# A change to a kernel

A Trainium2 kernel in raw Bass for eight cores. Each change is traced through the code before it is run; then its result is given, and at the end why.

## The inputs

From the reference program:

~~~python
D_MODEL = 1024
BATCH = 8
SEQ = 2048
DEPTH = 4
GRID_W = 64
HEAD_DIM = 64
N_Q_HEADS = 8
N_KV_HEADS = 2
Q_GROUP = N_Q_HEADS // N_KV_HEADS
ATTN_DIM = N_Q_HEADS * HEAD_DIM
KV_DIM = N_KV_HEADS * HEAD_DIM
Q_BLOCK = 128
ROPE_THETA = 10000.0
ROPE_AXIS_DIM = HEAD_DIM // 2
CONV_HEADS = 8
CONV_DIM = CONV_HEADS * HEAD_DIM
IN_DIM = ATTN_DIM + 2 * KV_DIM + 3 * CONV_DIM
MIX_DIM = ATTN_DIM + CONV_DIM
POOL_WINDOWS = (2, 4, 8, 16)
POOL_GROUP = D_MODEL // len(POOL_WINDOWS)
D_FF = 2816
N_EVEN = (DEPTH + 1) // 2
N_ODD = DEPTH // 2
RMS_EPS = 1e-6
kernel_name = "hybrid_attn_shortconv_pool_convffn_encoder"
def setup_inputs(seed: int = 0) -> dict:
    key = jax.random.key(seed)
    ks = jax.random.split(key, 12)
    f32 = jnp.float32
    x = jax.random.normal(ks[0], (BATCH, SEQ, D_MODEL), f32)
    norm_g = 1.0 + 0.05 * jax.random.normal(ks[1], (DEPTH, 4, D_MODEL), f32)
    mix_w_in = jax.random.normal(ks[2], (N_EVEN, D_MODEL, IN_DIM), f32) * D_MODEL ** -0.5
    q_norm_g = 1.0 + 0.05 * jax.random.normal(ks[3], (N_EVEN, HEAD_DIM), f32)
    k_norm_g = 1.0 + 0.05 * jax.random.normal(ks[4], (N_EVEN, HEAD_DIM), f32)
    sconv_w = jax.random.normal(ks[5], (N_EVEN, 3, CONV_DIM), f32) * 3 ** -0.5
    mix_w_out = jax.random.normal(ks[6], (N_EVEN, MIX_DIM, D_MODEL), f32) * MIX_DIM ** -0.5
    pool_w = jax.random.normal(ks[7], (N_ODD, len(POOL_WINDOWS), POOL_GROUP, POOL_GROUP), f32) * POOL_GROUP ** -0.5
    pool_scale = 1.0 + 0.1 * jax.random.normal(ks[8], (N_ODD, D_MODEL), f32)
    ffn_w_up = jax.random.normal(ks[9], (DEPTH, D_MODEL, 2 * D_FF), f32) * D_MODEL ** -0.5
    ffn_conv_w = jax.random.normal(ks[10], (DEPTH, 3, 2 * D_FF), f32) * 3 ** -0.5
    ffn_w_down = jax.random.normal(ks[11], (DEPTH, D_FF, D_MODEL), f32) * D_FF ** -0.5
    return {"x": x, "norm_g": norm_g, "mix_w_in": mix_w_in, "q_norm_g": q_norm_g,
            "k_norm_g": k_norm_g, "sconv_w": sconv_w, "mix_w_out": mix_w_out,
            "pool_w": pool_w, "pool_scale": pool_scale, "ffn_w_up": ffn_w_up,
            "ffn_conv_w": ffn_conv_w, "ffn_w_down": ffn_w_down}
~~~

## The kernel

This version passes the check below. Parts that the changes do not touch are left out, as marked.

~~~python
import itertools
from contextlib import ExitStack
import numpy as np
import concourse.bass as bass
import concourse.mybir as mybir
from concourse.bass_utils import run_bass_kernel_spmd
F32 = mybir.dt.float32
BF16 = mybir.dt.bfloat16
AF = mybir.ActivationFunctionType
ALU = mybir.AluOpType
S = 2048
D = 1024
NCH = 8
DFF = 2816
NFC = 22
DEPTH = 4
# ... lines 17 to 19 left out
SB_END = 229344
GR = 32
PERM64 = np.array([(d + 16) if (d % 32) < 16 else (d - 16) for d in range(64)])
POOL_W = (2, 4, 8, 16)
# ... lines 24 to 27 left out
        self.off = {}
    def add(self, name, ncols):
        self.off[name] = self.n
# ... lines 31 to 47 left out
    for gi in range(4):
# ... lines 49 to 52 left out
PL = make_prm_layout()
def fm(vec, nchunk):
    return np.ascontiguousarray(vec.reshape(nchunk, 128).T)
def pack_prm(norm_g, q_norm_g, k_norm_g, sconv_w, pool_scale, ffn_conv_w):
    prm = np.zeros((128, PL.n), np.float32)
# ... lines 58 to 77 left out
    for o_ in range(2):
        o = PL.off[f"psc{o_}"]
        prm[:, o:o + 8] = fm(pool_scale[o_], 8)
    for gi in range(4):
# ... lines 82 to 113 left out
    for base in (768 + 512, 768 + 1024, 768):
# ... lines 115 to 122 left out
def pack_w_out(w):
    return np.ascontiguousarray(w.reshape(8, 128, 8, 128).transpose(2, 1, 0, 3).reshape(8, 128, 1024))
def pack_w_up(w):
    u = w[:, :DFF].reshape(8, 128, NFC, 128)
    g = w[:, DFF:].reshape(8, 128, NFC, 128)
# ... lines 128 to 134 stand in the diff
    __slots__ = ("ap", "space", "lo", "hi", "p0", "p1")
    def __init__(self, ap, space, lo, hi, p0, p1):
        self.ap, self.space, self.lo, self.hi, self.p0, self.p1 = ap, space, lo, hi, p0, p1
class Buf:
    def __init__(self, t, space, off, ncols, es):
        self.t, self.space, self.off, self.ncols, self.es = t, space, off, ncols, es
    def __call__(self, c0, c1, p0=0, p1=128):
# ... lines 142 to 179 left out
class Prog:
# ... lines 181 to 183 left out
        self.sb_top = SB_BASE
# ... lines 185 to 188 left out
        self.at = {"sb": [[set() for _ in range(nsb)] for _ in range(2)],
                   "ps": [[set() for _ in range(nps)] for _ in range(2)]}
# ... lines 191 to 194 left out
        self.bias = 0
    def alloc(self, ncols, dtype, name=None):
        es = 4 if dtype == F32 else 2
        nbytes = (ncols * es + 31) // 32 * 32
        off = self.sb_top
        self.sb_top += nbytes
        assert self.sb_top <= SB_END, f"SBUF overflow {self.sb_top}"
        self.nbuf += 1
        t = self.nc.alloc_sbuf_tensor_at(f"{name or 'b'}_{self.nbuf}", [128, ncols], dtype, offset=off)
        return Buf(t, "sb", off, ncols, es)
    def alloc_at(self, off, ncols, dtype, name=None):
        es = 4 if dtype == F32 else 2
        self.nbuf += 1
        t = self.nc.alloc_sbuf_tensor_at(f"{name or 'b'}_{self.nbuf}", [128, ncols], dtype, offset=off)
        return Buf(t, "sb", off, ncols, es)
# ... lines 210 to 223 left out
    def add(self, eng, fn, reads=(), writes=(), dma=None, cost=100.0, table=None):
# ... lines 225 to 232 left out
        op.eng = eng
# ... lines 234 to 365 left out
    def emit(self):
        nc = self.nc
        with ExitStack() as st:
# ... lines 369 to 377 left out
            for eng in by_eng:
                seen = {}
                for op in by_eng[eng]:
                    last = {}
                    for p in op.deps:
                        po = self.ops[p]
                        key = ("d", po.dsem) if po.is_dma else ("e", po.eng)
                        at = po.dval if po.is_dma else place[p]
# ... lines 386 to 400 left out
            def run(engname, e):
                for op, last in plan[engname]:
                    need = []
                    for key, (_, p) in last:
                        sem = dsem[key[1]] if key[0] == "d" else esem[key[1]]
                        need.append((sem, self.ops[p].sigval))
# ... lines 407 to 419 left out
            with nc.Block() as block:
                @block.tensor
                def _(e):
                    run("pe", e)
                @block.scalar
                def _(e):
                    run("act", e)
                @block.vector
                def _(e):
                    run("dve", e)
                @block.gpsimd
                def _(e):
                    run("pool", e)
                @block.sync
                def _(e):
# ... lines 435 to 439 left out
    return n
def act_ns(out, ptrs):
    return 110.0 + 90.0 * ptrs + 0.833 * width(out)
def dve_ns(out, psum):
# ... lines 444 to 449 stand in the diff
    def __call__(self, c0, c1, p0=0, p1=128):
        assert 0 <= c0 < c1 <= self.ncols
        return self.parent(self.base + c0, self.base + c1, p0, p1)
class DummyBuf:
    def __call__(self, c0, c1, p0=0, p1=128):
        return View(None, "sb", 0, 0, p0, p1)
class Builder:
    def __init__(self, layers, plan=None):
        self.layers = layers
# ... lines 459 to 462 left out
        P = Prog(nc)
        P.record = plan is None
        self.P = P
        dt = nc.dram_tensor
        self.d_x = dt("xT", [NCH, 128, S], F32, kind="ExternalInput").ap()
        self.d_prm = dt("prm", [128, PL.n], F32, kind="ExternalInput").ap()
        self.d_cos = dt("cosT", [128, S], F32, kind="ExternalInput").ap()
        self.d_sin = dt("sinT", [128, S], F32, kind="ExternalInput").ap()
        self.d_win = dt("w_in", [2, NIN, 128, 1024], F32, kind="ExternalInput").ap()
# ... lines 472 to 478 stand in the diff
        self.xT = P.alloc(NCH * S, F32, "xT")
        self.HW = S + 2
        self.hT = P.alloc(NCH * self.HW, BF16, "hT")
        self.prm = P.alloc(PL.n, F32, "prm")
# ... lines 483 to 506 stand in the diff
    def xt(self, c, t0, t1):
        return self.xT(c * S + t0, c * S + t1)
    def ht(self, c, t0, t1):
        return self.hT(c * self.HW + t0 + 1, c * self.HW + t1 + 1)
# ... lines 511 to 513 left out
    def mm(self, out, lhsT, rhs, start, stop, cost=None):
        self.P.add("pe", lambda e: e.matmul(out.ap, lhsT.ap, rhs.ap, start=start, stop=stop),
                   reads=[lhsT, rhs], writes=[out],
                   cost=max(60.0, 2.5 + width(out) / 2.4) if cost is None else cost)
    def act(self, out, in_, func, bias=None, scale=1.0):
        reads = [in_]
        kw = {}
        if bias is not None:
            reads.append(bias)
            kw["bias"] = bias.ap
        if isinstance(scale, View):
            reads.append(scale)
            kw["scale"] = scale.ap
        else:
            kw["scale"] = float(scale)
        op = self.P.add("act", lambda e: e.activation(out=out.ap, in_=in_.ap, func=func, **kw),
                   reads=reads, writes=[out], cost=act_ns(out, len(reads) - 1), table=TABLE.get(func))
        op.rank = op.idx + self.P.bias + self.act_bias
# ... lines 532 to 535 left out
    def tt(self, eng, out, in0, in1, op):
        self.P.add(eng, lambda e: e.tensor_tensor(out=out.ap, in0=in0.ap, in1=in1.ap, op=op),
                   reads=[in0, in1], writes=[out], cost=self.ew_ns(eng, out, (in0, in1)))
    def stt(self, eng, out, in0, scalar, in1, op0, op1):
        reads = [in0, in1]
        if isinstance(scalar, View):
            reads.append(scalar)
            sc = scalar.ap
        else:
            sc = float(scalar)
        self.P.add(eng, lambda e: e.scalar_tensor_tensor(out=out.ap, in0=in0.ap, scalar=sc, in1=in1.ap, op0=op0, op1=op1),
                   reads=reads, writes=[out], cost=self.ew_ns(eng, out, (in0, in1)) + 40.0)
    def ts(self, eng, out, in0, s1, op0, s2=None, op1=None):
        reads = [in0]
        a1 = s1
        if isinstance(s1, View):
            reads.append(s1)
            a1 = s1.ap
        a2 = s2
        if isinstance(s2, View):
            reads.append(s2)
            a2 = s2.ap
        if op1 is None:
            self.P.add(eng, lambda e: e.tensor_scalar(out=out.ap, in0=in0.ap, scalar1=a1, scalar2=None, op0=op0),
                       reads=reads, writes=[out], cost=self.ew_ns(eng, out, (in0,)))
        else:
            self.P.add(eng, lambda e: e.tensor_scalar(out=out.ap, in0=in0.ap, scalar1=a1, scalar2=a2, op0=op0, op1=op1),
                       reads=reads, writes=[out], cost=self.ew_ns(eng, out, (in0,)))
    def recip(self, out, in_):
        self.P.add("dve", lambda e: e.reciprocal(out=out.ap, in_=in_.ap), reads=[in_], writes=[out], cost=100.0 + 6.37 * width(out))
    def memset(self, eng, out, val):
        self.P.add(eng, lambda e: e.memset(out.ap, val), writes=[out])
    def copy(self, eng, out, in_):
        self.P.add(eng, lambda e: e.tensor_copy(out=out.ap, in_=in_.ap), reads=[in_], writes=[out],
                   cost=self.ew_ns(eng, out, (in_,)))
# ... lines 571 to 573 left out
                   cost=dve_ns(out, False) + 60.0)
    def dma_in(self, queue, out, src_ap, key):
        self.P.add(queue, lambda e: e.dma_start(out=out.ap, in_=src_ap), writes=[out], dma=key,
# ... lines 577 to 592 stand in the diff
    def w_get(self, src_fn, ncols):
        if self.plan is None:
            self.w_reqs.append((src_fn, ncols))
            return self.dummy
        i = self.w_next_get
        self.w_next_get += 1
        assert self.plan[i][1] == ncols
# ... lines 600 to 610 stand in the diff
        while self.w_next_issue < len(self.plan) and self.w_next_issue < self.w_next_get + self.W_AHEAD:
            j = self.w_next_issue
            src_fn, ncols = self.plan[j]
            size = ncols * 2
            lo = self.w_head
            if lo + size > self.WRING_BYTES:
                lo = 0
            hi = lo + size
# ... lines 619 to 623 left out
            buf = self.w_bufcache[key]
            semk = f"w{j % self.W_NSEM}"
            op = self.P.add("pool", (lambda sf, b, n: (lambda e: e.dma_start(out=b(0, n).ap, in_=sf())))(src_fn, buf, ncols),
                            writes=[buf(0, ncols)], dma=semk, cost=ncols * 128 * 2 / 130.0)
            prev = self.w_semlast.get(semk)
# ... lines 629 to 631 left out
            self.w_items[j] = (lo, hi, buf, op)
            self.w_head = hi
            self.w_next_issue += 1
# ... lines 635 to 642 stand in the diff
        self.memset("dve", self.ones(0, 128), 1.0)
        self.memset("dve", self.blk(0, 128), 0.0)
# ... lines 645 to 873 stand in the diff
        def nb():
            turn[0] += 1
            return turn[1][turn[0] % len(turn[1])]
# ... lines 877 to 880 left out
        def win_get(k):
            return self.w_get((lambda e_=e, k_=k: self.d_win[e_, k_]), 1024)
        def proj(bank, wsl, t0, n=512):
# ... lines 884 to 888 left out
        self.P.add("dve", lambda en: en.reduce_max(out=self.cst(2, 3).ap, in_=self.prm(oq, oq + 64).ap,
                                                   axis=mybir.AxisListType.X, apply_absolute_value=True),
                   reads=[self.prm(oq, oq + 64)], writes=[self.cst(2, 3)])
        self.P.add("dve", lambda en: en.reduce_max(out=self.cst(3, 4).ap, in_=self.prm(ok, ok + 64).ap,
                                                   axis=mybir.AxisListType.X, apply_absolute_value=True),
# ... lines 894 to 901 stand in the diff
            self.dma_in("sp", ct(0, 512), self.d_cos[:, t0:t0 + 512], "cos0")
            self.dma_in("sp", stb(0, 512), self.d_sin[:, t0:t0 + 512], "sin0")
        def rope(wsl, tt, gname, j):
# ... lines 905 to 918 stand in the diff
            self.tt("pool", t1(0, 512), t1(0, 512), t2(0, 512), ALU.add)
            if j is not None:
                self.tt("dve", qT(j * S + t0, j * S + t0 + 512), t1(0, 512), r(0, 512), ALU.mult)
# ... lines 922 to 926 left out
        def values(wv, tk):
            b = nb()
            for kc in range(NCH):
                self.mm(self.bank(b, 0, 128), self.ht(kc, tk * 128, tk * 128 + 128),
                        wv(kc * 128, kc * 128 + 128), kc == 0, kc == NCH - 1)
# ... lines 932 to 943 stand in the diff
            wgb = win_get(13 + c)
            for tt in range(4):
# ... lines 946 to 952 stand in the diff
            for tt in range(4):
# ... lines 954 to 965 stand in the diff
            for d in range(NCH):
                wsl = self.w_get((lambda e_=e, d_=d: self.d_wout[e_, d_]), 1024)
                b = ybanks[d % len(ybanks)]
# ... lines 969 to 976 stand in the diff
                    self.copy("dve", evv, self.bank(b))
                    self.tt("pool", sq(0, 512), evv, evv, ALU.mult)
                else:
                    self.act(sq(0, 512), self.bank(b), AF.Square)
                    self.act(evv, self.bank(b), AF.Copy, scale=gv)
                if pend is not None:
                    self.mm(self.bank(sbank), self.ones(0, 128), pend(0, 512), d == 1, False)
                    yield
# ... lines 985 to 991 stand in the diff
                if shadow:
                    self.stt("dve", evv, evv, self.pc(f"g{li}_1", d), r(0, 512), ALU.mult, ALU.mult)
                    self.tt("dve", xv, xv, evv, ALU.add)
                else:
# ... lines 996 to 1002 stand in the diff
                else:
# ... lines 1004 to 1029 stand in the diff
            yield from queries(2)
            have[0] = 2
            yield from conv(2)
# ... lines 1033 to 1035 left out
        def outs():
            while landed[0] < 1:
                yield
            yield from outproj(0, (6,), 7, True, evs[0])
        landed = [0]
        fill = itertools.chain(rest(), outs())
# ... lines 1042 to 1053 stand in the diff
            g = j // 2
            sb0 = (i % 2) * 2
            for hh in range(2):
                p0, p1 = hh * 64, hh * 64 + 64
# ... lines 1058 to 1060 left out
            pt = ptbig[i % 3]
# ... lines 1062 to 1064 left out
        def pv_step(i):
            j, qt, kc = steps[i]
            g = j // 2
            pt = ptbig[i % 3]
# ... lines 1069 to 1079 left out
        for i in range(len(steps) + 1):
            if i < len(steps):
                j, qt, kc = steps[i]
# ... lines 1083 to 1092 left out
            if i >= 1:
                P.bias = -4000
                pv_step(i - 1)
# ... lines 1096 to 1104 stand in the diff
def get_builder(layers):
    key = tuple(layers)
    if key not in _CACHE:
# ... lines 1108 to 1144 left out
~~~

## The check

Each version is built for the chip and then run in the instruction-level simulator with its race detector on. The run must end, and the outputs must be finite and agree with the reference within bounds. A version can fail by a data race, a semaphore race, a deadlock, NaN or inf, wrong values, a read of memory that it has not written, or a refusal by the build. The simulator fills memory that was never written with NaN and refuses most reads of bytes that still belong to an earlier tile. The race detector takes semaphore waits and drains, with what follows from them, as order. Queue order serves between TensorE's matmuls and transposes, except in the row-tile case below; on another engine it does not order a compute instruction's write after an earlier compute instruction's read, whatever the distance. It also counts as data races, when nothing orders them, two engines on one PSUM bank and 32-partition quadrant, reads included; two matmuls from different row tiles of one tiling mode into one bank and quadrant; and two Pool instructions in which different Q7 cores both read or both write the same 16 partitions, the cores being counted from each operand's start partition. A wait on an engine's compute instruction covers its earlier compute instructions. Most reads of SBUF or PSUM bytes last written under another tensor's name are refused, padding included.

## Change 1, to the kernel above

~~~diff
--- before.py
+++ after.py
@@ -128,7 +128,7 @@
     ug = np.stack([u, g], axis=3)
     return np.ascontiguousarray(ug.transpose(2, 1, 0, 3, 4).reshape(NFC, 128, 2048))
 def pack_w_dn(w):
-    return np.ascontiguousarray(w.reshape(NFC, 128, 1024))
+    return np.ascontiguousarray(w.reshape(2, 11, 128, 8, 128).transpose(3, 0, 2, 1, 4).reshape(16, 128, 1408))
 def pack_w_pool(w):
     return np.ascontiguousarray(w.reshape(4, 2, 128, 256).transpose(0, 2, 1, 3).reshape(4, 128, 512))
 class View:
@@ -444,6 +444,7 @@
     return (200.0 if psum else 160.0) + 1.042 * width(out)
 def pool_ns(out):
     return 120.0 + 2.33 * width(out)
+WMAX = 688
 class Sub:
     def __init__(self, parent, base, ncols):
         self.parent, self.base, self.ncols = parent, base, ncols
@@ -472,7 +473,7 @@
         self.d_wout = dt("w_out", [2, 8, 128, 1024], F32, kind="ExternalInput").ap()
         self.d_wpool = dt("w_pool", [2, 4, 128, 512], F32, kind="ExternalInput").ap()
         self.d_wup = dt("w_up", [DEPTH, NFC, 128, 2048], F32, kind="ExternalInput").ap()
-        self.d_wdn = dt("w_dn", [DEPTH, NFC, 128, 1024], F32, kind="ExternalInput").ap()
+        self.d_wdn = dt("w_dn", [DEPTH, 16, 128, 1408], F32, kind="ExternalInput").ap()
         self.d_y = dt("yT", [NCH, 128, S], F32, kind="ExternalOutput").ap()
         pst = nc.alloc_psum_tensor("ps", [128, 4096], F32)
         self.ps = Buf(pst, "ps", 0, 4096, 4)
@@ -483,24 +484,57 @@
         self.ones = P.alloc(128, BF16, "ones")
         self.blk = P.alloc(128, BF16, "blk")
         self.cst = P.alloc(8, F32, "cst")
-        self.sqbig = P.alloc(8 * 512, BF16, "sqb")
-        self.sqb = [Sub(self.sqbig, k * 512, 512) for k in range(8)]
-        self.sqi = 0
-        self.tmp = [P.alloc(512, F32, "tmp") for _ in range(8)]
+        self.pgt = P.alloc(8, F32, "pgt")
+        self.psw = P.alloc(8, F32, "psw")
+        self.hsave = P.alloc(64, F32, "hsave")
         self.w_init()
-        self.tmi = 0
-        self.phase_base = P.sb_top
+        o = P.sb_top
+        self.sq_off = o
+        o += 8192
+        self.tmp_off = o
+        o += 4 * 4 * WMAX + 2 * 4 * WMAX
+        self.act_off = o
+        o += 30720
+        self.ev_off = o
+        o += 8 * 4 * WMAX
+        self.mix_off = o
+        assert o + 8192 <= SB_END, o
+        self.sqr = [P.alloc_at(self.sq_off + k * 2 * WMAX, WMAX, BF16, "sq") for k in range(4)]
+        self.ugr = [P.alloc_at(self.tmp_off + k * 4 * WMAX, WMAX, F32, "ug") for k in range(4)]
+        self.nrr = [P.alloc_at(self.tmp_off + (4 + k) * 4 * WMAX, WMAX, F32, "nr") for k in range(2)]
+        self.evs = [P.alloc_at(self.ev_off + k * 4 * WMAX, WMAX, F32, "ev") for k in range(8)]
+        self.actb = P.alloc_at(self.act_off, NFC * WMAX, BF16, "act")
+        WB = WMAX + 16
+        off = self.mix_off
+        self.rb = P.alloc_at(off, 32 + WMAX, F32, "rb")
+        off += 2880
+        self.hb = [P.alloc_at(off + q * 8 * WB, WB, F32, "hb") for q in range(2)]
+        self.sm = [P.alloc_at(off + q * 8 * WB + 4 * WB, WB, F32, "sm") for q in range(2)]
+        assert off + 16 * WB <= SB_END
+        self.turn = {}
         self.uid = 0
         self.act_bias = 0
+        self.store_out = False
+        self.out_ops = []
+        self.side = None
+        self.light = False
+        self.ev_free = NCH
         self.build()
+    def nxt(self, name, of):
+        k = self.turn.get(name, -1) + 1
+        self.turn[name] = k
+        return of[k % len(of)]
+    def unit(self, u, h, off=0):
+        ap = self.ps.t[0:128, u * 1024:(u + 1) * 1024].rearrange("p (a c) -> p a c", a=2)[:, :, off:off + h]
+        return View(ap, "ps", u * 4096, u * 4096 + 4096, 0, 128)
+    def two(self, v):
+        return View(v.ap.rearrange("p (a c) -> p a c", a=2), v.space, v.lo, v.hi, v.p0, v.p1)
+    def pair(self, u, n, buf):
+        if n <= 512:
+            return self.bank(2 * u, 0, n), buf(0, n)
+        return self.unit(u, n // 2), self.two(buf(0, n))
     def bank(self, b, c0=0, c1=512, p0=0, p1=128):
         return self.ps(b * 512 + c0, b * 512 + c1, p0, p1)
-    def nsq(self):
-        self.sqi = (self.sqi + 1) % len(self.sqb)
-        return self.sqb[self.sqi]
-    def ntmp(self):
-        self.tmi = (self.tmi + 1) % len(self.tmp)
-        return self.tmp[self.tmi]
     def pc(self, name, c=0):
         o = PL.off[name] + c
         return self.prm(o, o + 1)
@@ -577,16 +611,15 @@
                    cost=width(out) * 128 * 4 / 180.0)
     def dma_out(self, queue, dst_ap, in_, key):
         return self.P.add(queue, lambda e: e.dma_start(out=dst_ap, in_=in_.ap), reads=[in_], dma=key, cost=width(in_) * 128 * 4 / 180.0)
-    WRING_BYTES = 18432
-    W_AHEAD = 6
-    W_NSEM = 8
+    WRING_BYTES = 17920
+    W_AHEAD = 10
+    W_NSEM = 12
     def w_init(self):
         self.wbase = self.P.alloc(self.WRING_BYTES // 2, BF16, "wring")
         self.w_reqs = []
         self.w_next_get = 0
         self.w_next_issue = 0
         self.w_head = 0
-        self.w_dead = 0
         self.w_items = {}
         self.w_bufcache = {}
         self.w_semlast = {}
@@ -600,11 +633,10 @@
         self.w_fill()
         assert i in self.w_items, "weight ring too small for live set"
         return self.w_items[i][2]
-    def w_release(self):
+    def w_release(self, buf):
         if self.plan is None:
             return
-        self.w_dead = self.w_next_get
-        for k in [k for k in self.w_items if k < self.w_dead]:
+        for k in [k for k in self.w_items if k < self.w_next_get and self.w_items[k][2] is buf]:
             del self.w_items[k]
         self.w_fill()
     def w_fill(self):
@@ -635,8 +667,6 @@
     def build(self):
         P = self.P
         self.dma_in("sp", self.prm(0, PL.n), self.d_prm, "prm")
-        self.store_out = False
-        self.out_ops = []
         for tt in range(4):
             for c in range(NCH):
                 self.dma_in("sp", self.xt(c, tt * 512, tt * 512 + 512), self.d_x[c][:, tt * 512:tt * 512 + 512], f"x{tt}_{c}")
@@ -645,229 +675,255 @@
         self.memset("dve", self.blk(0, 64, 0, 64), 1.0)
         self.memset("dve", self.blk(64, 128, 64, 128), 1.0)
         self.memset("dve", self.cst(0, 1), EPS)
+        for c in range(NCH):
+            self.memset("pool", self.hT(c * self.HW, c * self.HW + 1), 0.0)
+            self.memset("pool", self.hT(c * self.HW + S + 1, c * self.HW + S + 2), 0.0)
         for li in self.layers:
-            P.sb_top = self.phase_base
             if li % 2 == 0:
                 self.attn_mixer(li)
             else:
-                self.pool_mixer(li)
-            P.sb_top = self.phase_base
+                self.pool_setup(li)
             self.ffn(li)
+        self.drain()
         fin = P.add("sp", None)
         fin.deps = [o.idx for o in self.out_ops]
         if self.plan is not None:
             P.emit()
-    def x_rstd(self, t0, n, statbank, out=None):
+    def pull(self, k):
+        while k > 0 and self.side is not None:
+            k -= 1
+            if next(self.side, 0) == 0:
+                self.side = None
+    def drain(self):
+        while self.side is not None:
+            self.pull(64)
+    def stat_mm(self, u, sq, n, first, last):
+        if n <= 512:
+            self.mm(self.bank(2 * u, 0, n), self.ones(0, 128), sq(0, n), first, last)
+            return
+        h = n // 2
+        for a in range(2):
+            self.mm(self.bank(2 * u + a, 0, h), self.ones(0, 128), sq(a * h, a * h + h), first, last)
+    def rstd(self, u, n, out):
+        pv, t = self.pair(u, n, self.nxt("nr", self.nrr))
+        self.act(t, pv, AF.Ln, bias=self.cst(0, 1), scale=1.0 / D)
+        self.act(out, View(t.ap if n <= 512 else t.ap.rearrange("p a c -> p (a c)"), t.space, t.lo, t.hi, 0, 128), AF.Exp, scale=-0.5)
+    def x_stat(self, u, x0, n):
         for c in range(NCH):
-            sq = self.nsq()
-            xv = self.xt(c, t0, t0 + n)
-            self.act(sq(0, n), xv, AF.Square)
-            self.mm(self.bank(statbank, 0, n), self.ones(0, 128), sq(0, n), c == 0, c == NCH - 1)
-        return self.rsqrt_bank(statbank, n, 1.0 / D, out=out)
-    def rsqrt_bank(self, statbank, n, scale, out=None):
-        ln = self.ntmp()
-        self.act(ln(0, n), self.bank(statbank, 0, n), AF.Ln, bias=self.cst(0, 1), scale=scale)
-        if out is not None:
-            self.act(out, ln(0, n), AF.Exp, scale=-0.5)
-            return None
-        r = self.ntmp()
-        self.act(r(0, n), ln(0, n), AF.Exp, scale=-0.5)
-        return r
-    def prenorm_pads(self):
+            sq = self.nxt("sq", self.sqr)
+            self.act(sq(0, n), self.xt(c, x0, x0 + n), AF.Square)
+            self.stat_mm(u, sq, n, c == 0, c == NCH - 1)
+            yield 1
+    def prenorm(self, gname, x0, n, u=3):
+        yield from self.x_stat(u, x0, n)
+        r = self.nxt("nr", self.nrr)
+        self.rstd(u, n, r(0, n))
+        yield 1
         for c in range(NCH):
-            self.memset("pool", self.hT(c * self.HW, c * self.HW + 1), 0.0)
-            self.memset("pool", self.hT(c * self.HW + S + 1, c * self.HW + S + 2), 0.0)
-    def prenorm_tile(self, gname, tt):
-        t0 = tt * 512
-        r = self.x_rstd(t0, 512, 6 + (tt % 2))
-        for c in range(NCH):
-            self.stt("dve", self.ht(c, t0, t0 + 512), self.xt(c, t0, t0 + 512),
-                     self.pc(gname, c), r(0, 512), ALU.mult, ALU.mult)
-    def prenorm_to_hT(self, gname):
-        self.prenorm_pads()
-        for tt in range(4):
-            self.prenorm_tile(gname, tt)
-    def post_evac(self, ybank, n, d, gname, scale=None, on_act=False, comb=None):
-        evv = self.ev[d](0, n)
-        sq = self.nsq()
-        if scale is None:
-            self.act(sq(0, n), self.bank(ybank, 0, n), AF.Square)
-            if on_act:
-                self.act(evv, self.bank(ybank, 0, n), AF.Copy, scale=self.pc(gname, d))
-            else:
-                self.ts("dve", evv, self.bank(ybank, 0, n), self.pc(gname, d), ALU.mult)
-        else:
-            self.act(sq(0, n), self.bank(ybank, 0, n), AF.Square, scale=scale)
-            if on_act:
-                self.act(evv, self.bank(ybank, 0, n), AF.Copy, scale=comb)
-            else:
-                self.ts("dve", evv, self.bank(ybank, 0, n), self.pc(gname, d), ALU.mult, scale, ALU.mult)
-        return sq
-    def post_apply(self, statbank, t0, n):
-        r = self.rsqrt_bank(statbank, n, 1.0 / D)
+            self.stt("dve", self.ht(c, x0, x0 + n), self.xt(c, x0, x0 + n), self.pc(gname, c), r(0, n), ALU.mult, ALU.mult)
+            yield 1
+    def evac(self, u, d, n, su, gain, scale=None, last=None):
+        sq = self.nxt("sq", self.sqr)
+        pv, sv = self.pair(u, n, sq)
+        self.act(sv, pv, AF.Square, scale=1.0 if scale is None else scale)
+        pv, ev = self.pair(u, n, self.evs[d])
+        self.act(ev, pv, AF.Copy, scale=gain)
+        self.stat_mm(su, sq, n, d == 0, d == NCH - 1)
+    def post(self, su, x0, n, store=False):
+        r = self.nxt("nr", self.nrr)
+        self.rstd(su, n, r(0, n))
+        yield 1
+        self.ev_free = 0
         for d in range(NCH):
-            evv = self.ev[d](0, n)
-            self.tt("dve", evv, evv, r(0, n), ALU.mult)
-            xv = self.xt(d, t0, t0 + n)
-            self.tt("dve", xv, xv, evv, ALU.add)
-            if self.store_out:
-                self.out_ops.append(self.dma_out("sp", self.d_y[d][:, t0:t0 + n], xv, f"y{t0}_{d}"))
-    def pool_mixer(self, li):
-        P = self.P
+            ev = self.evs[d](0, n)
+            xv = self.xt(d, x0, x0 + n)
+            self.tt("dve", ev, ev, r(0, n), ALU.mult)
+            yield 1
+            self.tt("dve" if store and d % 2 else "pool", xv, xv, ev, ALU.add)
+            self.ev_free = d + 1
+            yield 1
+            if store:
+                self.out_ops.append(self.dma_out("sp", self.d_y[d][:, x0:x0 + n], xv, f"y{x0}_{d}"))
+    def pool_setup(self, li):
         o = li // 2
-        PADW = 8
-        W = S + 2 * PADW
-        self.ev = [P.alloc(512, F32, "ev") for _ in range(8)]
-        hf = [P.alloc(W, F32, "hf") for _ in range(2)]
-        sa = [P.alloc(W, F32, "sa")]
-        sb = [P.alloc(W, F32, "sb")]
-        rfull = P.alloc(S, F32, "rfull")
-        pgt = P.alloc(8, F32, "pgt")
         po_, go_ = PL.off[f"psc{o}"], PL.off[f"g{li}_1"]
-        self.tt("dve", pgt(0, 8), self.prm(po_, po_ + 8), self.prm(go_, go_ + 8), ALU.mult)
-        for b in hf:
-            self.memset("pool", b(0, PADW), 0.0)
-            self.memset("pool", b(PADW + S, W), 0.0)
-        for tt in range(4):
-            self.x_rstd(tt * 512, 512, 6 + (tt % 2), out=rfull(tt * 512, tt * 512 + 512))
+        for gi in range(4):
+            self.ts("dve", self.psw(2 * gi, 2 * gi + 2), self.prm(po_ + 2 * gi, po_ + 2 * gi + 2), 1.0 / POOL_W[gi], ALU.mult)
+        self.tt("dve", self.pgt(0, 8), self.psw(0, 8), self.prm(go_, go_ + 8), ALU.mult)
+    OB = (0, 680, 1364, 2048)
+    def pool_part(self, li, k, b0, b1):
+        o = li // 2
+        n = b1 - b0
+        o0, o1 = self.OB[k], self.OB[k + 1]
+        m = o1 - o0
+        rb, hb, sm = self.rb, self.hb, self.sm
+        if k > 0:
+            q = self.pool_n
+            self.copy("dve", rb(0, 32), rb(q, q + 32))
+        self.pool_n = n
+        yield from self.x_stat(3, b0, n)
+        self.rstd(3, n, rb(32, 32 + n))
+        yield 1
         for c in range(NCH):
             gi = c // 2
             w = POOL_W[gi]
-            h = hf[c % 2]
-            A = sa[0]
-            B = sb[0]
-            for hh in range(2):
-                t0 = hh * 1024
-                self.stt("dve", h(PADW + t0, PADW + t0 + 1024), self.xt(c, t0, t0 + 1024), self.pc(f"g{li}_0", c),
-                         rfull(t0, t0 + 1024), ALU.mult, ALU.mult)
-            def lvl(dst, src, lo, hi, s0, s1, eng):
-                half = (lo + hi) // 2
-                for (a, b_) in ((lo, half), (half, hi)):
-                    self.tt(eng, dst(a + PADW, b_ + PADW), src(a + s0 + PADW, b_ + s0 + PADW),
-                            src(a + s1 + PADW, b_ + s1 + PADW), ALU.add)
-            lvl(A, h, -7, S + 7, -1, 0, "dve")
-            cur = A
-            if w >= 4:
-                lvl(B, A, -6, S + 6, -1, 1, "dve")
-                cur = B
-            if w >= 8:
-                lvl(A, B, -4, S + 4, -2, 2, "dve")
-                cur = A
-            if w >= 16:
-                lvl(B, A, 0, S, -4, 4, "dve")
-                cur = B
-            nl = w // 2
-            ol = PL.off[f"pfl{gi}"]
-            self.tt("dve", cur(PADW, PADW + nl), cur(PADW, PADW + nl), self.prm(ol, ol + nl), ALU.mult)
+            h, A = hb[c % 2], sm[c % 2]
+            t1 = min(o1 + 8, b1)
+            def at(buf, a, b):
+                return buf(a - o0 + 8, b - o0 + 8)
+            if k == 0:
+                self.memset("pool", h(0, 8), 0.0)
+            else:
+                self.copy("pool", h(0, 8), self.hsave(c * 8, c * 8 + 8))
+            if k == 2:
+                self.memset("pool", h(8 + m, 16 + m), 0.0)
+            self.stt("dve", at(h, o0, t1), self.xt(c, o0, t1), self.pc(f"g{li}_0", c),
+                     rb(o0 - b0 + 32, t1 - b0 + 32), ALU.mult, ALU.mult)
+            yield 1
+            if k < 2:
+                self.copy("pool", self.hsave(c * 8, c * 8 + 8), at(h, o1 - 8, o1))
+            eng = "dve" if c % 2 else "pool"
+            ext = {2: (0,), 4: (1, 0), 8: (3, 2, 0), 16: (7, 6, 4, 0)}[w]
+            move = 0
+            for lv, e in enumerate(ext):
+                lo, hi = o0 - e, o1 + e
+                if lv == 0:
+                    self.tt(eng, at(A, lo, hi), at(h, lo - 1, hi - 1), at(h, lo, hi), ALU.add)
+                    self.act(at(h, o0, o1), at(h, o0, o1), AF.Copy, scale=float(w))
+                else:
+                    d = 1 << (lv - 1)
+                    self.tt(eng, at(A, lo - move - d, hi - move - d), at(A, lo - move - d, hi - move - d),
+                            at(A, lo - move + d, hi - move + d), ALU.add)
+                    move += d
+                yield 1
+            if k == 0:
+                nl = w // 2
+                ol = PL.off[f"pfl{gi}"]
+                self.tt("dve", at(A, -move, nl - move), at(A, -move, nl - move), self.prm(ol, ol + nl), ALU.mult)
             nr = w // 2 - 1
-            if nr > 0:
+            if k == 2 and nr > 0:
                 orr = PL.off[f"pfr{gi}"]
-                self.tt("dve", cur(PADW + S - nr, PADW + S), cur(PADW + S - nr, PADW + S), self.prm(orr, orr + nr), ALU.mult)
-            for hh in range(2):
-                t0 = hh * 1024
-                self.stt("dve", self.ht(c, t0, t0 + 1024), cur(PADW + t0, PADW + t0 + 1024), 1.0 / w,
-                         h(PADW + t0, PADW + t0 + 1024), ALU.mult, ALU.subtract)
-        yb = 0
-        wp = [self.w_get((lambda o_=o, g_=gi: self.d_wpool[o_, g_]), 512) for gi in range(4)]
-        for tt in range(4):
-            t0 = tt * 512
-            sb_ = 6 + (tt % 2)
-            pend = None
-            for d in range(NCH):
-                gi, dd = d // 2, d % 2
-                b = yb % 6
-                yb += 1
-                for cc in range(2):
-                    self.mm(self.bank(b), wp[gi](cc * 256 + dd * 128, cc * 256 + dd * 128 + 128),
-                            self.ht(2 * gi + cc, t0, t0 + 512), cc == 0, cc == 1)
-                sq = self.post_evac(b, 512, d, f"g{li}_1", scale=self.pc(f"psc{o}", d), on_act=True, comb=pgt(d, d + 1))
-                if pend is not None:
-                    self.mm(self.bank(sb_), self.ones(0, 128), pend[0](0, 512), pend[1] == 0, False)
-                pend = (sq, d)
-            self.mm(self.bank(sb_), self.ones(0, 128), pend[0](0, 512), False, True)
-            self.post_apply(sb_, t0, 512)
-        self.w_release()
-        self.prenorm_to_hT(f"g{li}_2")
+                self.tt("dve", at(A, S - nr - move, S - move), at(A, S - nr - move, S - move), self.prm(orr, orr + nr), ALU.mult)
+            self.tt("pool", self.ht(c, o0, o1), at(A, o0 - move, o1 - move), at(h, o0, o1), ALU.subtract)
+            yield 1
+        hm = m // 2
+        for gi in range(4):
+            wp = self.w_get((lambda o_=o, g_=gi: self.d_wpool[o_, g_]), 512)
+            for dd in range(2):
+                d = 2 * gi + dd
+                u = self.nxt("unit", self.ring)
+                for a in range(2):
+                    for cc in range(2):
+                        self.mm(self.bank(2 * u + a, 0, hm), wp(cc * 256 + dd * 128, cc * 256 + dd * 128 + 128),
+                                self.ht(2 * gi + cc, o0 + a * hm, o0 + a * hm + hm), cc == 0, cc == 1)
+                self.evac(u, d, m, 3, self.pgt(d, d + 1), scale=self.psw(d, d + 1))
+                yield 1
+            self.w_release(wp)
+        yield from self.post(3, o0, m)
+        yield from self.prenorm(f"g{li}_2", o0, m)
     def ffn(self, li):
-        P = self.P
-        self.store_out = (li == self.layers[-1])
-        self.ev = [P.alloc(512, F32, "ev") for _ in range(8)]
-        actb = P.alloc(NFC * 1024, BF16, "act")
         fo = PL.off[f"fcw{li}"]
+        odd = li % 2 == 1
+        cuts = (0, 688, 1372, 2048)
+        heads = (0, 686, 1370, 2048)
+        last = li == self.layers[-1]
         def cw(tap, ch):
             return self.prm(fo + tap * 44 + ch, fo + tap * 44 + ch + 1)
-        tiles = [(0, 342), (342, 342), (684, 340)]
-        pair = 0
-        pend_tail = [None]
-        for hf in range(2):
-            base = hf * 1024
+        def after(k):
+            x0, n = cuts[k], cuts[k + 1] - cuts[k]
+            yield from self.post(2, x0, n, store=last)
+            if last:
+                return
+            if odd:
+                yield from self.prenorm(f"g{li + 1}_0", heads[k], heads[k + 1] - heads[k])
+            else:
+                yield from self.pool_part(li + 1, k, cuts[k], cuts[k + 1])
+        for k in range(3):
+            x0, n = cuts[k], cuts[k + 1] - cuts[k]
+            h = n // 2
+            self.ring = (0, 1, 2)
+            late = None
             for c in range(NFC):
                 wsl = self.w_get((lambda l_=li, c_=c: self.d_wup[l_, c_]), 2048)
-                for (st_, n) in tiles:
-                    t0 = base + st_
-                    bu = (pair % 3) * 2
-                    bg = bu + 1
-                    pair += 1
-                    for kc in range(NCH):
-                        self.mm(self.bank(bu, 0, n + 2), wsl(kc * 256, kc * 256 + 128), self.ht(kc, t0 - 1, t0 + n + 1),
-                                kc == 0, kc == NCH - 1)
-                    for kc in range(NCH):
-                        self.mm(self.bank(bg, 0, n + 2), wsl(kc * 256 + 128, kc * 256 + 256), self.ht(kc, t0 - 1, t0 + n + 1),
-                                kc == 0, kc == NCH - 1)
-                    tu = self.ntmp()
-                    tg = self.ntmp()
-                    gl = self.ntmp()
-                    self.act(tu(0, n), self.bank(bu, 1, n + 1), AF.Copy, scale=cw(1, c))
-                    self.act(tg(0, n), self.bank(bg, 1, n + 1), AF.Copy, scale=cw(1, NFC + c))
-                    self.stt("dve", tu(0, n), self.bank(bu, 0, n), cw(0, c), tu(0, n), ALU.mult, ALU.add)
-                    self.stt("dve", tg(0, n), self.bank(bg, 0, n), cw(0, NFC + c), tg(0, n), ALU.mult, ALU.add)
-                    self.stt("dve", tu(0, n), self.bank(bu, 2, n + 2), cw(2, c), tu(0, n), ALU.mult, ALU.add)
-                    self.stt("dve", tg(0, n), self.bank(bg, 2, n + 2), cw(2, NFC + c), tg(0, n), ALU.mult, ALU.add)
-                    if pend_tail[0] is not None:
-                        pend_tail[0]()
-                    def tail(gl=gl, tg=tg, tu=tu, n=n, c=c, st_=st_):
-                        self.act(gl(0, n), tg(0, n), AF.Gelu_apprx_tanh)
-                        self.tt("pool", actb(c * 1024 + st_, c * 1024 + st_ + n), gl(0, n), tu(0, n), ALU.mult)
-                    pend_tail[0] = tail
-                self.w_release()
-            if pend_tail[0] is not None:
-                pend_tail[0]()
-                pend_tail[0] = None
-            for t2 in range(2):
-                a0 = t2 * 512
-                t0 = base + a0
-                for c in range(NFC):
-                    wsl = self.w_get((lambda l_=li, c_=c: self.d_wdn[l_, c_]), 1024)
-                    for d in range(NCH):
-                        self.mm(self.bank(d), wsl(d * 128, d * 128 + 128), actb(c * 1024 + a0, c * 1024 + a0 + 512),
-                                c == 0, c == NFC - 1)
-                    self.w_release()
-                prev = None
-                first = True
-                for d in (7, 0, 1, 2, 3, 4, 5, 6):
-                    sq = self.post_evac(d, 512, d, f"g{li}_3")
-                    if prev is not None:
-                        self.mm(self.bank(7), self.ones(0, 128), prev(0, 512), first, False)
-                        first = False
-                    prev = sq
-                self.mm(self.bank(7), self.ones(0, 128), prev(0, 512), False, True)
-                self.post_apply(7, t0, 512)
+                got = []
+                for ug in range(2):
+                    u = self.nxt("unit", self.ring)
+                    for a in range(2):
+                        t0 = x0 + a * h
+                        for kc in range(NCH):
+                            self.mm(self.bank(2 * u + a, 0, h + 2), wsl(kc * 256 + ug * 128, kc * 256 + ug * 128 + 128),
+                                    self.ht(kc, t0 - 1, t0 + h + 1), kc == 0, kc == NCH - 1)
+                    t = self.nxt("ug", self.ugr)
+                    t2 = self.two(t(0, n))
+                    ch = c + ug * NFC
+                    self.act(t2, self.unit(u, h, 1), AF.Copy, scale=cw(1, ch))
+                    self.stt("dve", t2, self.unit(u, h, 0), cw(0, ch), t2, ALU.mult, ALU.add)
+                    self.stt("dve", t2, self.unit(u, h, 2), cw(2, ch), t2, ALU.mult, ALU.add)
+                    got.append(t)
+                    self.pull(1 if self.light else 2)
+                self.w_release(wsl)
+                if late is not None:
+                    late()
+                def late(tu=got[0], tg=got[1], c=c):
+                    self.act(tg(0, n), tg(0, n), AF.Gelu_apprx_tanh)
+                    self.tt("pool", self.actb(c * n, c * n + n), tg(0, n), tu(0, n), ALU.mult)
+            late()
+            for d in range(NCH):
+                u = d % 2
+                self.ring = (1 - u,)
+                for q in range(2):
+                    wsl = self.w_get((lambda l_=li, i_=2 * d + q: self.d_wdn[l_, i_]), 1408)
+                    for c in range(11):
+                        cc = q * 11 + c
+                        for a in range(2):
+                            self.mm(self.bank(2 * u + a, 0, h), wsl(c * 128, c * 128 + 128),
+                                    self.actb(cc * n + a * h, cc * n + a * h + h), cc == 0, cc == NFC - 1)
+                    self.w_release(wsl)
+                    self.pull(4)
+                while self.side is not None and self.ev_free <= d:
+                    self.pull(1)
+                self.evac(u, d, n, 2, self.pc(f"g{li}_3", d))
+            self.drain()
+            self.side = after(k)
+            self.ev_free = 0
+            self.pull(1)
+            self.light = odd
     def attn_mixer(self, li):
         P = self.P
         e = li // 2
-        self.prenorm_to_hT(f"g{li}_0")
-        qT = P.alloc(4 * S, BF16, "qT")
-        kT = P.alloc(2 * S, BF16, "kT")
+        A = self.act_off
+        qT = P.alloc_at(A, 4 * S, BF16, "qT")
+        kT = P.alloc_at(A + 16384, 2 * S, BF16, "kT")
+        ct = P.alloc_at(A + 24576, 512, F32, "cos")
+        stb = P.alloc_at(A + 26624, 512, F32, "sin")
+        convT = P.alloc_at(self.ev_off, 4 * S, BF16, "convT")
+        z = P.alloc_at(self.ev_off + 16384, S + 2, F32, "z")
         VW = 16 * 2 * 128
-        vaug = P.alloc(VW, BF16, "vaug")
-        convT = P.alloc(4 * S, BF16, "convT")
-        late = P.sb_top
-        z = P.alloc(S + 2, F32, "z")
-        ct = P.alloc(512, F32, "cos")
-        stb = P.alloc(512, F32, "sin")
-        P.sb_top = late
-        evs = [[P.alloc(512, F32, "ev") for _ in range(8)], [P.alloc_at(kT.off + k * 2048, 512, F32, "ev") for k in range(8)]]
+        V = self.ev_off + 24608
+        vaug = P.alloc_at(V, VW, BF16, "vaug")
+        assert V + 10240 <= SB_END and A + 30720 <= self.ev_off
+        offs = [A + 24576, A + 26624, A + 28672] + [self.ev_off + 16384 + 2048 * k for k in range(4)] + [V + 8192]
+        ev0 = [P.alloc_at(v, 512, F32, "ev") for v in offs]
+        offs = [A + 16384 + 2048 * k for k in range(4)] + [V + 2048 * k for k in range(4)]
+        ev1 = [P.alloc_at(v, 512, F32, "ev") for v in offs]
+        evs = [ev0, ev1]
+        small = [P.alloc_at(self.tmp_off + 2048 * k, 512, F32, "tmp") for k in range(8)]
+        num, den = small[0], small[1]
+        ptbig = [P.alloc_at(self.sq_off + 2048 * k, 1024, BF16, "pt") for k in range(3)]
+        sq2 = [P.alloc_at(self.sq_off + 6144 + 1024 * k, 512, BF16, "sq") for k in range(2)]
         so = PL.off[f"scw{e}"]
+        early = small[:5] + [ev0[2], ev0[7]]
+        tmps = [early]
+        def ntmp():
+            return self.nxt("tmp", tmps[0])
+        def nsq():
+            return self.nxt("sq2", sq2)
+        def rsq(bank, scale):
+            ln = ntmp()
+            self.act(ln(0, 512), self.bank(bank), AF.Ln, bias=self.cst(0, 1), scale=scale)
+            r = ntmp()
+            self.act(r(0, 512), ln(0, 512), AF.Exp, scale=-0.5)
+            return r
         fill_banks = (6, 7)
         lead_banks = (0, 1, 2, 3, 4, 5)
         turn = [0, lead_banks]
@@ -894,8 +950,6 @@
                    reads=[self.prm(ok, ok + 64)], writes=[self.cst(3, 4)])
         self.tt("dve", self.cst(1, 2), self.cst(2, 3), self.cst(3, 4), ALU.mult)
         self.ts("dve", self.cst(1, 2), self.cst(1, 2), -8.0, ALU.mult)
-        self.memset("pool", z(0, 1), 0.0)
-        self.memset("pool", z(S + 1, S + 2), 0.0)
         self.memset("pool", vaug(0, VW), 1.0)
         def tables(tt):
             t0 = tt * 512
@@ -905,14 +959,14 @@
             t0 = tt * 512
             b1, b3 = nb(), nb()
             yield from proj(b1, wsl, t0)
-            sq = self.nsq()
+            sq = nsq()
             self.act(sq(0, 512), self.bank(b1), AF.Square)
-            t1 = self.ntmp()
-            t2 = self.ntmp()
+            t1 = ntmp()
+            t2 = ntmp()
             self.ts("dve", t1(0, 512), self.bank(b1), self.pc(gname), ALU.mult)
             self.mm(self.bank(b3), self.blk(0, 128), sq(0, 512), True, True)
             yield
-            r = self.rsqrt_bank(b3, 512, 1.0 / 64)
+            r = rsq(b3, 1.0 / 64)
             self.shuffle(t2(0, 512), t1(0, 512))
             self.tt("dve", t1(0, 512), t1(0, 512), ct(0, 512), ALU.mult)
             self.tt("pool", t2(0, 512), t2(0, 512), stb(0, 512), ALU.mult)
@@ -932,12 +986,13 @@
             for g in range(2):
                 o = (tk * 2 + g) * 128
                 self.act(vaug(o, o + 64), self.bank(b, g * 64, g * 64 + 64), AF.Copy)
-        def queries(tt):
-            tables(tt)
+        def queries(tt, load=True):
+            if load:
+                tables(tt)
             for j in range(4):
                 wm = win_get(j)
                 yield from rope(wm, tt, f"gq{e}", j)
-                self.w_release()
+                self.w_release(wm)
         def conv(c):
             wgc = win_get(5 + c)
             wci = win_get(9 + c)
@@ -946,7 +1001,7 @@
                 t0 = tt * 512
                 b1, b2 = nb(), nb()
                 yield from proj(b1, wgc, t0)
-                g = self.ntmp()
+                g = ntmp()
                 self.copy("dve", g(0, 512), self.bank(b1))
                 yield from proj(b2, wci, t0)
                 self.tt("dve", z(1 + t0, 1 + t0 + 512), self.bank(b2), g(0, 512), ALU.mult)
@@ -954,12 +1009,13 @@
                 t0 = tt * 512
                 b3 = nb()
                 yield from proj(b3, wgb, t0)
-                t = self.ntmp()
+                t = ntmp()
                 self.ts("dve", t(0, 512), z(1 + t0, 1 + t0 + 512), self.prm(so + 4 + c, so + 4 + c + 1), ALU.mult)
                 self.stt("dve", t(0, 512), z(t0, t0 + 512), self.prm(so + c, so + c + 1), t(0, 512), ALU.mult, ALU.add)
                 self.stt("dve", t(0, 512), z(t0 + 2, t0 + 514), self.prm(so + 8 + c, so + 8 + c + 1), t(0, 512), ALU.mult, ALU.add)
                 self.tt("dve", convT(c * S + t0, c * S + t0 + 512), self.bank(b3), t(0, 512), ALU.mult)
-            self.w_release()
+            for w in (wgc, wci, wgb):
+                self.w_release(w)
         def outproj(tt, ybanks, sbank, shadow, ev):
             t0 = tt * 512
             pend = None
@@ -969,8 +1025,8 @@
                 for kc in range(NCH):
                     self.mm(self.bank(b), wsl(kc * 128, kc * 128 + 128), mixT(kc, t0, t0 + 512), kc == 0, kc == NCH - 1)
                     yield
-                self.w_release()
-                sq = self.nsq()
+                self.w_release(wsl)
+                sq = nsq()
                 evv = ev[d](0, 512)
                 gv = self.pc(f"g{li}_1", d)
                 if shadow:
@@ -985,7 +1041,7 @@
                 pend = sq
             self.mm(self.bank(sbank), self.ones(0, 128), pend(0, 512), False, True)
             yield
-            r = self.rsqrt_bank(sbank, 512, 1.0 / D)
+            r = rsq(sbank, 1.0 / D)
             for d in range(NCH):
                 evv = ev[d](0, 512)
                 xv = self.xt(d, t0, t0 + 512)
@@ -996,7 +1052,7 @@
                     self.tt("dve", evv, evv, r(0, 512), ALU.mult)
                     self.tt("pool", xv, xv, evv, ALU.add)
             for c in range(NCH):
-                sq = self.nsq()
+                sq = nsq()
                 xv = self.xt(c, t0, t0 + 512)
                 if shadow:
                     self.tt("pool", sq(0, 512), xv, xv, ALU.mult)
@@ -1004,26 +1060,38 @@
                     self.act(sq(0, 512), xv, AF.Square)
                 self.mm(self.bank(sbank), self.ones(0, 128), sq(0, 512), c == 0, c == NCH - 1)
                 yield
-            r = self.rsqrt_bank(sbank, 512, 1.0 / D)
+            r = rsq(sbank, 1.0 / D)
             for c in range(NCH):
                 self.stt("dve", self.ht(c, t0, t0 + 512), self.xt(c, t0, t0 + 512),
                          self.pc(f"g{li}_2", c), r(0, 512), ALU.mult, ALU.mult)
         def drain(it):
             for _ in it:
                 pass
-        wk = win_get(4)
-        wv = win_get(17)
         for tt in range(4):
+            if li == self.layers[0]:
+                drain(self.prenorm(f"g{li}_0", tt * 512, 512, u=3))
+            elif tt == 2:
+                self.drain()
+            if tt == 2:
+                tmps[0] = small[2:]
+                self.memset("pool", z(0, 1), 0.0)
+                self.memset("pool", z(S + 1, S + 2), 0.0)
+            wk = win_get(4)
+            wv = win_get(17)
             tables(tt)
-            drain(rope(wk, tt, f"gk{e}", None))
+            for _ in rope(wk, tt, f"gk{e}", None):
+                self.pull(1)
             for tk in range(tt * 4, tt * 4 + 4):
                 values(wv, tk)
-        self.w_release()
-        drain(queries(0))
+                self.pull(2)
+            self.w_release(wk)
+            self.w_release(wv)
+            if tt < 2:
+                for _ in queries(tt, False):
+                    self.pull(1)
         turn[1] = fill_banks
         have = [0]
         def rest():
-            yield from queries(1)
             have[0] = 1
             yield from conv(0)
             yield from conv(1)
@@ -1042,12 +1110,6 @@
         steps = [(j, qt, kc) for qt in range(4) for j in range(4) for kc in range(16)]
         RATE = 2.75
         credit = [0.0]
-        ptbig = [Sub(self.sqbig, k * 1024, 1024) for k in range(3)]
-        self.sqb = [Sub(self.sqbig, k * 512, 512) for k in range(6, 8)]
-        num = P.alloc_at(self.tmp[0].off, 512, F32, "num")
-        den = P.alloc_at(self.tmp[1].off, 512, F32, "den")
-        tmps = self.tmp
-        self.tmp = tmps[2:]
         self.act_bias = -8000
         def qk_step(i):
             j, qt, kc = steps[i]
@@ -1096,9 +1158,6 @@
                 P.bias = 0
         drain(fill)
         self.act_bias = 0
-        self.tmp = tmps
-        self.sqb = [Sub(self.sqbig, k * 512, 512) for k in range(8)]
-        self.prenorm_pads()
         for tt in range(1, 4):
             drain(outproj(tt, (0, 1, 2, 3, 4), 5 + tt % 3, False, evs[tt % 2]))
 _CACHE = {}
~~~

### Trace

1. The hunks in order.
 - `pack_w_dn` and `d_wdn` go from [22,128,1024] to [16,128,1408] per layer.
 - `WMAX = 688` is added.
 - The builder state is replaced. `pgt`, `psw` and `hsave` become persistent allocations. Fixed offsets hold `sqr`, `ugr`, `nrr`, `evs`, `actb`, `rb`, `hb` and `sm`. New helpers address a PSUM unit of two banks.
 - The weight ring is 17920 bytes with 10 ahead, 12 semaphores and release by buffer.
 - `build` keeps `pool_setup` for odd layers and gains `drain`.
 - New generators `x_stat`, `prenorm`, `post` and `pool_part` run as `self.side`, pulled from inside `ffn`.
 - `ffn` takes three column parts, 688, 684 and 676 wide.
 - `attn_mixer` uses `alloc_at` overlays, local temporaries and pulls.

2. Does the new down-projection layout index correctly? The reshape (2,11,128,8,128) with transpose (3,0,2,1,4) gives row 2*d+q, partition, then c*128+column. The code reads `i_=2 * d + q` and `wsl(c * 128, c * 128 + 128)` against `cc = q * 11 + c`. For d=0, q=0, c=0 this is slot 0, block 0. For d=3, q=1, c=5 it is slot 7, cc=16. For d=7, q=1, c=10 it is slot 15, cc=21. The layout and the indices agree.

3. Does the space fit? The new region spans 8192 + 16512 + 30720 + 22016 + 14144 = 91584 bytes. Ahead of it lie xT 65536, hT 32800, the ring 17920, ones and blk 512, cst, pgt, psw and hsave 352, and prm, whose column count and `SB_BASE` sit in omitted lines. The total cannot be formed exactly. The asserts on `SB_END` are the only guard shown, so no finding is made.

4. PSUM units. `unit(u,h,off)` covers banks 2u and 2u+1, and each half holds h+2 = 346 columns at most, below the 512 that the Trainium skill gives for one bank. The matmuls of the two halves go to separate banks, each with its own start at kc == 0. The stat sum for unit 2 or 3 likewise starts at d == 0 and stops at d == 7 in each bank. In the down projection, units 0 and 1 alternate and `self.ring = (1 - u,)` gives side work the other one. A side evacuation ends its product group before it yields, and the side's stat groups, open over the yields, stay in unit 3, which the ring and the down projection do not use, so no open group is interrupted in its own bank.

5. Do halos in hT survive the side writes? Part k=1 reads from column 687 (`t0 - 1`). Side work for the next layer writes k=0 heads 0..686 when the current layer is odd, and `OB` 0..680 when it is even. Neither touches 687. Part k=2 reads from 1371, above 1370 and 1364. The halo holds.

6. Pool window arithmetic in place, first trip, w=16, k=0, o0=0, o1=680.
 - Level 0 writes A over -7..687 from h over -8..687, inside columns 0..696.
 - Level 1 (d=1) stores t at t-1 from t-1 and t+1. Level 2 (d=2) stores t at t-3 from t-3 and t+1. Level 3 (d=4) stores at t-7 from t-7 and t+1.
 - `move` becomes 7, and the final read `at(A, o0 - move, o1 - move)` starts at column 1.
 - h is scaled by w after level 0 has read it and after `hsave` took its copy, and the factor 1/w sits in `psw`.
 - For k=1, `rb(o0 - b0 + 32, ...)` starts at 680-688+32 = 24, and columns 0..32 were copied from `rb(q, q + 32)` with q=688, the last 32 written.
 
 The arithmetic closes.

7. Who writes `psw` and `pgt` before `pool_part` reads them? The reads are in `self.evac(u, d, m, 3, self.pgt(d, d + 1), scale=self.psw(d, d + 1))`. Inside `evac`, `self.act(sv, pv, AF.Square, scale=...)` takes psw as a [128,1] operand, and the `AF.Copy` takes pgt. The only writes are in `pool_setup`: `self.ts("dve", self.psw(...))` and `self.tt("dve", self.pgt(0, 8), ...)`. `P.alloc` writes nothing, and the memsets printed in `build` cover ones, blk, cst and the hT pads only.

8. The order of calls, for layers starting 0, 1.
 - `build` takes li=0: `attn_mixer(0)`, then `self.ffn(0)`.
 - In `ffn(0)` `odd` is False and layer 0 is not the last, so `after(0)` ends in `yield from self.pool_part(li + 1, k, ...)`, that is `pool_part(1, 0, 0, 688)`.
 - At the end of k=0 `self.side = after(k)` is set. During k=1 it is pulled twice per up-projection unit, 44 units, and four times per down half. Before k=1 sets its own side, `self.drain()` finishes whatever is left.
 - So every evacuation of `pool_part(1, 0)` is added within `ffn(0)`, and those of `pool_part(1, 1)` within k=2 of the same call.
 - `pool_setup(1)` is called only when the loop reaches li=1, after `ffn(0)` has returned. Only part k=2 is left to run after it, inside `ffn(1)`.

9. Could the recorder put the setup first? `add` takes reads and writes in call order. The body of its dependency tracking and the scheduler are among the omitted lines. On the printed order the later DVE write follows an earlier read of the same bytes, and tracking by address would keep the read first. No printed `bias` or `rank` is set around `pool_setup` to lift it. The allocations `pgt` and `psw` are private and overlaid by no `alloc_at`, so nothing else has written them: the ScalarE reads are of never-written SBUF. For layer 3 the same order would give parts 0 and 1 the scales of layer 1, wrong values as well.

10. Does a printed case avoid it? The `last` return skips `pool_part` only for the final layer. A builder given layers starting at 0 and followed by 1 meets it; the layer list is chosen in omitted lines. The guard `if li == self.layers[0]` for prenorm exists only in the even mixer, and an odd layer's pool mixing is reached only through the preceding `ffn`, so any list that covers the model runs the path.

11. Remaining places.
 - Attention overlays: `vaug` is memset whole before use, `z` has its pads set at tt == 2 after `self.drain()`, and `ct` and `stb` are loaded whole.
 - `ptbig` and `sq2` start at sq_off and sq_off+6144, the latter above `sqr`, which ends at 5504.
 - The pending side work that reaches `attn_mixer(2)` is post and prenorm only. It uses `evs`, `nrr` and `sqr`, and the early temporaries end at 10240, below `nrr` at 11008.
 
 No earlier fault was found.

12. Weighing. The read of `psw(0, 1)` and `pgt(0, 1)` in the first pool part of layer 1 comes before their only writer in the printed order and hangs on no timing. The bytes were never written, so the simulator's NaN filling is what ScalarE would take as its scale. The forecast is a failure by a read of unwritten memory. The alternative naming is the NaN that it spreads through `evs` into xT.

Verdict before the run: it reads memory that it has not written, or goes out of bounds (chance of passing: 4 in 100).

### Result

The version read memory that it had not written, or went out of bounds.

~~~text
RuntimeError: Attempt to read data for sbuf tensor psw_8_50 (id: 13) accessed memory that's uninitialized
~~~

## Trying a fix

Steps 7 and 8 found this fault: `psw_8_50` is the eight-column `psw`, read before `pool_setup(1)`. The repair tried here orders setup ahead of `ffn(0)`. Calling it for `li + 1` after each even mixer also cures layer 3's stale scales in step 9.

~~~diff
--- before.py
+++ after.py
@@ -682,6 +682,6 @@
             if li % 2 == 0:
                 self.attn_mixer(li)
-            else:
-                self.pool_setup(li)
+                if li != self.layers[-1]:
+                    self.pool_setup(li + 1)
             self.ffn(li)
         self.drain()
~~~

Both scale tiles are now written before any part of the following pool layer reads them. Layer 1's last part is drained at the end of k=0 in `ffn(1)`, so the setup for layer 3 cannot replace scales still needed. No space, weight request or semaphore is added. The remaining risk is a later fault hidden by the stop: a race in the side work, a wrong halo, or an overlay in the second attention mixer. The printed indices and overlays recount well. Chance of passing: 77 in 100.

The patched version passed the check.

The run confirms that writing both tiles before `ffn(li)` cures the fault in the check; the patched version was not run on a chip. The patch gives up no printed overlap and keeps the side work. One call also mends layer 3's stale scales, but no run tested that part alone. It relies on an odd layer following its even one in the list, and leaves out the setup when the even layer is the last.

## Why change 1 failed

A constant has to be written before its first reader in program order. That an unwritten byte stops most reads, this one included, is the check's rule. Before change 1, `pool_mixer(li)` formed `pgt` at its own start and took the Square's scale from `prm`, so setup came first. A chip would be harmed too (not run): by the code's own order, layer 1's first two parts would be scaled by whatever bytes lay there, and layer 3's by the wrong layer's values.

The trace in hindsight. Steps 7 and 8 decided it, and both hold. Step 1 is false in "`build` keeps `pool_setup`": the old line was `self.pool_mixer(li)`, and `pool_setup` is new. Step 11 is false in "the early temporaries end at 10240": that holds for `small[:5]`, but `early` also has `ev0[2]` at `act_off` + 28672 and `ev0[7]` at `ev_off` + 32800. Both miss `evs`, which end at `ev_off` + 22016, `nrr` and `sqr`. Step 9 left the scheduler open, and step 3 the space total, both on left-out lines; the results settle that the read did come first and that the build fitted.

To carry over. When a change lets one layer's loop issue the next layer's work early, check that every per-layer constant this work reads is written, in program order, before the early work first reads it, and, where the layers share one buffer, after the previous layer's last read of it.
